# A change to a kernel

A Trainium2 kernel in raw Bass. Each change is traced through the code before it is run; then its result is given, and at the end why.

## The inputs

From the reference program:

~~~python
D_MODEL = 1024
BATCH = 1
SEQ = 1024
DEPTH = 1
CHUNK = 64
GDN_HEADS = 4
GDN_DK = 128
GDN_DV = 128
GDN_CONV = 4
SWA_Q_HEADS = 8
SWA_KV_HEADS = 2
SWA_HEAD_DIM = 64
WINDOW = 128
WIN_CHUNKS = WINDOW // CHUNK
D_MIX = GDN_HEADS * GDN_DV + SWA_Q_HEADS * SWA_HEAD_DIM
GDN_QKV = 2 * GDN_HEADS * GDN_DK + GDN_HEADS * GDN_DV
GDN_Z = GDN_HEADS * GDN_DV
SWA_Q = SWA_Q_HEADS * SWA_HEAD_DIM
SWA_KV = SWA_KV_HEADS * SWA_HEAD_DIM
D_PROJ = GDN_QKV + GDN_Z + 2 * GDN_HEADS + SWA_Q + 2 * SWA_KV
N_GROUPS = 4
EXPERTS_PER_GROUP = 4
N_EXPERTS = N_GROUPS * EXPERTS_PER_GROUP
TOP_K = 2
D_EXPERT = 256
EPS = 1e-6
kernel_name = "hybrid_gdn_swa_sink_hier_moe"
_drawn_inputs = setup_inputs
def setup_inputs(seed: int = 0) -> dict:
    key = jax.random.key(seed)
    ks = jax.random.split(key, 20)
    f32 = jnp.float32
    nrm = lambda k, shape, s: jax.random.normal(k, shape, f32) * s
    dt = jnp.exp(jax.random.uniform(ks[4], (DEPTH, GDN_HEADS), f32, np.log(1e-3), np.log(1e-1)))
    return {
        "x": jax.random.normal(ks[0], (BATCH, SEQ, D_MODEL), f32),
        "attn_norm_g": 1.0 + nrm(ks[1], (DEPTH, D_MODEL), 0.02),
        "w_in": nrm(ks[2], (DEPTH, D_MODEL, D_PROJ), D_MODEL ** -0.5),
        "conv_w": nrm(ks[3], (DEPTH, GDN_CONV, GDN_QKV), GDN_CONV ** -0.5),
        "gdn_a_log": jnp.log(jax.random.uniform(ks[5], (DEPTH, GDN_HEADS), f32, 1.0, 16.0)),
        "gdn_dt_bias": dt + jnp.log(-jnp.expm1(-dt)),
        "gdn_out_norm_g": 1.0 + nrm(ks[6], (DEPTH, GDN_DV), 0.02),
        "swa_q_norm_g": 1.0 + nrm(ks[7], (DEPTH, SWA_HEAD_DIM), 0.02),
        "swa_k_norm_g": 1.0 + nrm(ks[8], (DEPTH, SWA_HEAD_DIM), 0.02),
        "swa_sinks": nrm(ks[9], (DEPTH, SWA_Q_HEADS), 0.5),
        "w_out": nrm(ks[10], (DEPTH, D_MIX, D_MODEL), D_MIX ** -0.5),
        "ffn_norm_g": 1.0 + nrm(ks[11], (DEPTH, D_MODEL), 0.02),
        "w_group": nrm(ks[12], (DEPTH, D_MODEL, N_GROUPS), D_MODEL ** -0.5),
        "b_group": nrm(ks[13], (DEPTH, N_GROUPS), 0.01),
        "w_expert": nrm(ks[14], (DEPTH, D_MODEL, N_EXPERTS), D_MODEL ** -0.5),
        "b_expert": nrm(ks[15], (DEPTH, N_EXPERTS), 0.01),
        "w_gate_up": nrm(ks[16], (DEPTH, N_EXPERTS, D_MODEL, 2 * D_EXPERT), D_MODEL ** -0.5),
        "w_down": nrm(ks[17], (DEPTH, N_EXPERTS, D_EXPERT, D_MODEL), D_EXPERT ** -0.5),
    }
def setup_inputs(seed=0):
    import zlib
    import numpy as np
    out = dict(_drawn_inputs(seed))
    spreads = {}
    factors = {'attn_norm_g': 2.721,
     'gdn_out_norm_g': 13.13,
     'swa_q_norm_g': 8.0,
     'swa_k_norm_g': 8.0,
     'swa_sinks': 8.0,
     'b_group': 64.0,
     'b_expert': 64.0,
     'ffn_norm_g': 8.0}
    for name, (base, spread) in spreads.items():
        noise = np.random.default_rng([zlib.crc32(name.encode()), seed]).standard_normal(out[name].shape)
        drawn = base * np.exp(spread * noise) if base else spread * noise
        out[name] = __import__('jax').numpy.asarray(drawn.astype(out[name].dtype))
    for name, factor in factors.items():
        out[name] = (out[name] * factor).astype(out[name].dtype)
    return out
~~~

## The kernel

This version passes the check below. Parts that the changes do not touch are left out, as marked.

~~~python
from collections import namedtuple
from contextlib import ExitStack
import numpy as np
import concourse.bass as bass
from concourse import mybir
F32 = mybir.dt.float32
I32 = mybir.dt.int32
ALU = mybir.AluOpType
ACT = mybir.ActivationFunctionType
AX_X = mybir.AxisListType.X
P = 128
EPS = 1e-6
D = 1024
T = 1024
NT = T // P
KD = D // P
# ... lines 17 to 33 left out
GROUPS, EPG, NE, DE = 4, 4, 16, 256
# ... lines 35 to 39 left out
RING = 4
# ... lines 41 to 53 left out
def build(nc, x, x_turned, attn_norm_g, w_in, conv_w, a_log, dt_bias, out_norm_g, q_norm_g, k_norm_g, sinks,
          w_out, ffn_norm_g, b_group, b_expert, w_router, w_gate_up, w_down, out, dbg=None):
    with ExitStack() as ctx:
        def sb(name, shape, dt=F32):
            return ctx.enter_context(nc.sbuf_tensor(name, [P] + shape, dt))
        def sems(names, about=""):
            return namedtuple("Signals", names)(*[ctx.enter_context(nc.semaphore(about + n)) for n in names.split()])
        h_mid = nc.dram_tensor("h_mid", [T, D], F32).ap()
        w_sb = sb("w_sb", [KD, DPROJ])
        wo_sb = sb("wo_sb", [KD, D])
# ... lines 64 to 68 left out
        gain1 = sb("gain1", [KD])
        gain2 = sb("gain2", [KD])
# ... lines 71 to 79 left out
        w_rt = sb("w_rt", [KD, QUARTER])
# ... lines 81 to 83 left out
        hT = sb("hT", [KD, P])
        xT = sb("xT", [KD, P])
# ... lines 86 to 93 left out
        kd_vt = sb("kd_vt", [2 * H, P])
        kd, vt = kd_vt[:, 0:H, :], kd_vt[:, H:2 * H, :]
# ... lines 96 to 102 left out
        X = sb("X", [H, P])
# ... lines 104 to 114 left out
        free = w_sb[:, :, :].rearrange("p k n -> p (k n)")
        taken, taken_early = [0], [0]
        def part(*shape, early=False):
            n = int(np.prod(shape))
            whole, used = (xT[:, :, :].rearrange("p k n -> p (k n)"), taken_early) if early else (free, taken)
            a = whole[:, used[0]:used[0] + n]
            used[0] += n
            assert taken[0] <= KD * DPROJ and taken_early[0] <= D
# ... lines 123 to 127 left out
        ring = [(part(KD, 2 * DE), part(DE // P, D)) for _ in range(RING - 1)]
# ... lines 129 to 154 left out
        row_d, gate_d = part(SPILL), part(SPILL)
        none, to_f = part(2 * NE), part(2 * NE)
        slot_rows, half_slots, spill_slots = [part(n).bitcast(I32) for n in (NE, 2 * NE, SPILL)]
        y_mix = sb("y_mix", [D])
        sc = sb("sc", [QH, P])
        pT = sb("pT", [QH, P])
        xr = sc[:, :, :].rearrange("p h n -> p (h n)")
        sc_last = xt[:, :].rearrange("p (h n) -> p h n", n=P)
        def scores(t):
            return sc_last if t == NT - 1 else sc
        def late_banks(t):
            return (pm[0], pm[1]) if t == NT - 2 else (pm[6], pm[7])
        def ya_bank(t):
            return pm[6] if t == NT - 2 else pm[2]
        def halves_turned(t, n):
            return NT - 2 + 2 * (t - NT + 2) + n + 1
        def flat(tile):
            return tile[:, :, :].rearrange("p a b -> p (a b)")
        hg = [flat(qkvT)[:, 0:D], xr, y_mix[:, :]]
        hg_half = [flat(t)[:, n * 512:n * 512 + 512] for t in (XT_qkT, V_S) for n in range(2)]
        hgT = flat(ctmp)[:, 0:D].rearrange("p (k n) -> p k n", n=P)
        hgT_half = [flat(ci)[:, c * 512:c * 512 + 512].rearrange("p (k n) -> p k n", n=P) for c in range(2)]
        h_last = flat(ci)[:, 0:D]
        yo = [tail[:, 0:D], xt[:, :], flat(hT)]
        yo_half = [pqkv[:, n * 512:n * 512 + 512] for n in range(3)] + [flat(kd_vt)[:, 0:512]]
        tnh = flat(X)[:, 0:DE]
# ... lines 181 to 186 stand in the diff
        hot_row = [pqkv[:, u * P:(u + 1) * P] for u in range(12)] + [left[:, u * P:(u + 1) * P] for u in range(4, 8)]
        hot_gate = ([xt[:, u * P:(u + 1) * P] for u in range(8)] + [flat(hT)[:, u * P:(u + 1) * P] for u in range(8)])
        n_gu = KD * 2 * DE
        ring.append((flat(wo_sb)[:, 0:n_gu].rearrange("p (k n) -> p k n", k=KD),
                     flat(wo_sb)[:, n_gu:n_gu + 2 * D].rearrange("p (k n) -> p k n", k=2)))
        yT, hT2, r, o, o2 = pT, pT, vt, X, Y
        pm = [ctx.enter_context(nc.psum_tensor(f"pm{i}", [P, 512], F32)) for i in range(8)]
        def heads(bank, n=P):
            return bank[:, 0:4 * n].rearrange("p (h n) -> p h n", h=4)
        def wide(ap4, n=P):
            return ap4.unsqueeze(2).broadcast_to([P, ap4.shape[1], n])
        L = sems("gain1_loaded consts_loaded masks_made weights_ready dve_consts x_loaded xT_loaded xr_loaded mid_stored")
        half_w_loaded = [ctx.enter_context(nc.semaphore(f"half_w_loaded{c}")) for c in range(2)]
        w_loaded = [ctx.enter_context(nc.semaphore(f"w_loaded{c}")) for c in range(NC_)]
        wo_loaded = ctx.enter_context(nc.semaphore("wo_loaded"))
        F = sems("ssx_ready rstd_ready rstd_spread hT_ready chunk_done chunk_copied halo_ready conv_step"
                 " tap_ready conv_done tanh_ready qkvT_ready swa_squared swa_gained qkn_ready u_ready"
                 " exp_ready ln_ready la_ready tz_ready hz_ready gsz_ready front_step scale_step")
        B = sems("kv_turned q_turned sq_ready vt_ready diff_ready dT_exp"
                 " eg_ready kk_done qk_done aT_ready qkT_ready aTm_ready xT0_ready x0_ready y_done"
                 " y_copied z_done zt_done x_updated xT_updated ks_done r_ready v0_done v_ready o2_done kd_ready s_done s_updated"
                 " o_ready ya_ready swa_turned qT_ready kWin_ready kOld_ready vWin_ready scores_done"
                 " sc_ready p_ready p_turned pT_ready pv_done sums_done g_ready sink_exp yb_ready y_turned yT_ready out_done"
                 " xm_ready ss2_ready hm_ready hm_turned hT2_ready quarters_done quarters_ready logits_done lg_ready back_step late_step")
# ... lines 211 to 217 stand in the diff
        half_moved = [ctx.enter_context(nc.semaphore(f"half_moved{b}")) for b in range(HOUT)]
        w1_loaded, w2_loaded = [[ctx.enter_context(nc.semaphore(f"{n}{b}")) for b in range(RING)]
                                for n in "w1_loaded w2_loaded".split()]
        def uses(p, n):
            return p // n + 1
        def nth(i, c=0):
# ... lines 224 to 229 stand in the diff
            return 4 * i + (2, 3, 4, 1)[part] if i < NE else 2 * NE + 2 * i + part + 1
        def added(i, part):
            if i == NE - 1:
                return 4 * i + part + 1
            return 4 * i + (1, 3, 4, 2)[part] if i < NE else 2 * NE + 2 * i + part + 1
        LEFT, RIGHT, FIRST, SECOND = range(4)
        def down_bank(i, n):
            return pm[0] if i == NE - 1 and n else pm[4]
        block = ctx.enter_context(nc.Block())
        def later(t):
            return not isinstance(t, int) or t > 0
        def run_tiles(start, front, body, late, eng):
            start(0)
            front(0)
            body(0, 1, None, 2)
            for i in range(1, NT - 2):
                body(i, i + 1, i - 1, i + 2)
            body(NT - 2, NT - 1, NT - 3, None)
            body(NT - 1, None, NT - 2, None)
            late(NT - 1)
        @block.sync
        def _(sp):
            sp.dma_start(xt[:, :], x[0, 0:P, :]).then_inc(L.x_loaded, 16)
            sp.dma_start(xT[:, :, :], x_turned[0]).then_inc(L.xT_loaded, 16)
            def load_w(c):
                c0, n = CHUNKS[c]
                k = 0
                if c < 2:
                    k = KD // 2
# ... lines 259 to 270 left out
            def load_x(t):
                if later(t):
                    sp.wait_ge(F.ssx_ready, t)
                    sp.dma_start(xt[:, :], x[0, bass.ts(t, P), :]).then_inc(L.x_loaded, 16)
                    sp.wait_ge(F.hT_ready, 2 * t)
                    sp.dma_start(xT[:, :, :], x_turned[t]).then_inc(L.xT_loaded, 16)
            def load_gate_up(i):
                if i >= RING:
                    sp.wait_ge(M.gu_done, nth(i - RING, 2))
                sp.dma_start(ring[i % RING][0],
                             w_gate_up[0, ORDER[i]].rearrange("(k p) n -> p k n", p=P)).then_inc(w1_loaded[i % RING], 16)
            def load_down(i):
                if i >= RING:
                    sp.wait_ge(M.down_done, product(i - RING, FIRST))
                sp.dma_start(ring[i % RING][1],
# ... lines 286 to 321 left out
            with sp.If(spilled > 2 ** NE - 1):
                sp.wait_ge(R.texp_ready, 1)
                for j in range(SPILL):
                    e = sp.value_load(texp[0:1, j:j + 1], min_val=0, max_val=NE - 1)
                    sp.wait_ge(M.gu_done, nth(NE + j) - 1)
                    sp.dma_start(ring[0][0], w_gate_up[0, bass.ds(e, 1)].rearrange("o (k p) n -> p (o k) n", p=P)
                                 ).then_inc(w1_loaded[0], 16)
                    sp.wait_ge(M.down_done, product(NE + j, LEFT) - 1)
                    sp.dma_start(ring[0][1], w_down[0, bass.ds(e, 1)].rearrange("o (k p) n -> p (o k) n", p=P)
# ... lines 331 to 334 left out
        def _(pe):
            def mm(o_, l_, r_, start=True, stop=True):
                return pe.matmul(o_, lhsT=l_, rhs=r_, start=start, stop=stop, skip_group_check=True)
            def turn(o_, in_):
                return pe.transpose(o_, in_, ident[:, :])
            def keep_busy(bank, n):
                for _ in range(n):
                    mm(bank[:, :], ident[:, :], ident[:, None, :].broadcast_to([P, 4, P]))
# ... lines 343 to 347 left out
            def project(t, c, ks=range(KD)):
                c0, n = CHUNKS[c]
                if ks[0] == 0:
                    if c < 2:
                        pe.wait_ge(F.hT_ready, 2 * t + 1 + c)
# ... lines 353 to 358 left out
                if c < 2 and t == 0:
                    for k0 in (0, KD // 2):
                        if k0:
                            pe.wait_ge(w_loaded[c], 16)
                            pe.wait_ge(F.hT_ready, 2)
                        for h in range(H):
                            for k in range(k0, k0 + KD // 2):
                                ins = mm(pm[FIRST_BANKS[c][h]][:, 0:P], w_sb[:, k, c0 + h * P:c0 + (h + 1) * P],
                                         hT[:, k, :], k == 0, k == KD - 1)
                elif c < 3:
                    for h in range(H):
                        for k in ks:
                            if c == h == 0 and k == KD // 2:
                                pe.wait_ge(F.hT_ready, 2 * t + 2)
                            ins = mm(pm[BANK[c]][:, h * P:(h + 1) * P], w_sb[:, k, c0 + h * P:c0 + (h + 1) * P], hT[:, k, :],
                                     k == 0, k == KD - 1)
                else:
                    for k in ks:
                        ins = mm(pm[BANK[c]][:, 0:n], hT[:, k, :], w_sb[:, k, c0:c0 + n], k == 0, k == KD - 1)
                if ks[-1] == KD - 1:
# ... lines 379 to 388 left out
            def turn_y(t):
                pe.wait_ge(B.ya_ready, t + 1)
                pe.wait_ge(B.yb_ready, t + 1)
                for k in range(KD):
                    ins = turn(pm[6 + k // 4][:, (k % 4) * P:(k % 4 + 1) * P], y_mix[:, k * P:(k + 1) * P])
                ins.then_inc(B.y_turned, 1)
            def out_half(t, n, ks=range(KD), first=0, last=KD - 1):
# ... lines 396 to 399 left out
            def turn_xm(t):
                for n in range(2):
                    pe.wait_ge(B.xm_ready, 2 * t + n + 1)
                    for k in range(4):
                        ins = turn(late_banks(t)[n][:, k * P:(k + 1) * P], xr[:, (4 * n + k) * P:(4 * n + k + 1) * P])
                    ins.then_inc(B.hm_turned, 1)
            def logits(t):
                for k in range(KD):
# ... lines 408 to 428 left out
            def turn_kv(t):
# ... lines 430 to 435 left out
                for h in range(H):
                    turn(pm[2][:, h * P:(h + 1) * P], qkvT[:, H + h, :])
                for h in range(H):
                    ins = turn(pm[3][:, h * P:(h + 1) * P], qkvT[:, 2 * H + h, :])
# ... lines 440 to 445 left out
            def turn_g(t):
                pe.wait_ge(B.g_ready, t + 1)
                for h in range(H):
                    ins = turn(pm[5][:, h * P:(h + 1) * P], bs[:, 12 + h:13 + h].broadcast_to([P, P]))
                ins.then_inc(B.sums_done, 1)
            def window_rows(t):
                pe.wait_ge(B.yb_ready, t + 1)
                for k in range(4, KD):
                    ins = turn(pm[7][:, (k % 4) * P:(k % 4 + 1) * P], y_mix[:, k * P:(k + 1) * P])
# ... lines 455 to 458 left out
                out_half(t, 0, range(4, KD), 4, 3)
                if t == NT - 2:
# ... lines 461 to 464 left out
                    out_half(t, 1, range(6, KD), 4, 3)
                else:
                    out_half(t, 1, range(4, KD), 4, 3)
                pe.wait_ge(B.ya_ready, t + 1)
                for k in range(4):
                    ins = turn(ya_bank(t)[:, k * P:(k + 1) * P], y_mix[:, k * P:(k + 1) * P])
# ... lines 471 to 480 left out
            def body(t, nx, pv, nn):
# ... lines 482 to 485 left out
                def ahead(c, ks=range(KD)):
# ... lines 487 to 502 left out
                if pv is not None and nx is not None:
# ... lines 504 to 506 left out
                    out_half(pv, 0, range(3, KD))
# ... lines 508 to 534 left out
                for l in range(n):
# ... lines 536 to 564 left out
                    elif l == 2:
# ... lines 566 to 568 left out
                        for g in range(GRP):
                            turn(pm[6][:, g * P:(g + 1) * P],
                                 qkn[:, KVH * g:KVH * g + KVH, :].rearrange("p h d -> p (h d)"))
                        turn(pm[7][:, 0:P], qkn[:, QH:QH + KVH, :].rearrange("p h d -> p (h d)")).then_inc(B.swa_turned, 1)
                        pe.wait_ge(B.r_ready, t + 1)
                        for h in range(H):
                            ins = turn(pm[4][:, h * P:(h + 1) * P], qkvT[:, h, :])
                        ins.then_inc(B.q_turned, 1)
                    elif l == 3:
                        ahead(3, range(4, KD))
                        ahead(4, range(0, 2))
                    elif l == 4:
                        ahead(4, range(2, KD))
                    elif l == 5:
                        pe.wait_ge(B.p_ready, t + 1)
                        for h in range(QH):
                            ins = turn(pm[6 + h // 4][:, (h % 4) * P:(h % 4 + 1) * P], scores(t)[:, h, :])
# ... lines 586 to 637 left out
                ahead(5, range(4, KD))
# ... lines 639 to 691 left out
            def nothing(bank):
                return pe.transpose(bank[LO, 0:CH], eye[LO, :], ident[LO, LO])
            def if_filled(i, c, bank, products, signal):
                e = ORDER[i]
                with pe.If((spilled, thirds)[c] % 2 ** (e + 1) > 2 ** e - 1):
                    products().then_inc(signal, 1)
                with pe.Else():
                    nothing(bank).then_inc(signal, 1)
            def if_filled_both(i, banks, free, products, signal):
                e = ORDER[i]
                free(0)
                with pe.If(spilled % 2 ** (e + 1) > 2 ** e - 1):
                    products(0).then_inc(signal, 1)
                    free(1)
                    with pe.If(thirds % 2 ** (e + 1) > 2 ** e - 1):
                        products(1).then_inc(signal, 1)
                    with pe.Else():
                        nothing(banks[1]).then_inc(signal, 1)
                with pe.Else():
                    nothing(banks[0]).then_inc(signal, 2)
            def weights(i):
                return (0, NE // RING + i - NE) if i >= NE else (i % RING, i // RING)
            def turn_rows(i):
                pe.wait_ge(gathered[i % IN], 16 * uses(i, IN))
                if i == NE:
                    pe.wait_ge(M.y_ready, added(i - 1, RIGHT))
                if i:
                    pe.wait_ge(M.hT_ready, rows_copied(i, 0) - 2)
                for k in range(KD):
                    ins = turn(pm[k // 4][:, (k % 4) * P:(k % 4 + 1) * P], hg[i % IN][:, k * P:(k + 1) * P])
                ins.then_inc(M.turned, 1)
            def turn_halves(i):
                def products(c):
                    u = 2 * i + c
                    pe.wait_ge(half_gathered[u % HIN], 16 * uses(u, HIN))
                    for k in range(4):
                        ins = turn(pm[c][:, k * P:(k + 1) * P], hg_half[u % HIN][:, k * P:(k + 1) * P])
                    return ins
                if_filled_both(i, pm[0:2], lambda c: None, products, M.turned)
            def gate_up(i):
                w, n = weights(i)
                bank = pm[2 + i % 2]
# ... lines 734 to 752 stand in the diff
                            ins = mm(pm[6 + c][half, :], hgT_half[c][:, k, half], ring[w][0][:, 4 * d + k, :], k == 0, k == 3)
                    return ins
# ... lines 755 to 771 stand in the diff
                    pe.wait_ge(M.y_ready, added(i, LEFT))
                for k in range(DE // P):
                    ins = mm(down_bank(i, n)[:, :], gluT[i % 2][:, k, :], ring[w][1][:, k, n * 512:(n + 1) * 512], k == 0, k == 1)
                ins.then_inc(M.down_done, 1)
            def down_half(i, c):
# ... lines 777 to 783 stand in the diff
                    pe.wait_ge(R.table_ready, 1)
                def products():
                    for k in range(DE // P):
                        for n, half in enumerate(HALVES):
                            ins = mm(bank[half, :], gluT_half[c][:, k, :], ring[w][1][:, k, n * 512:(n + 1) * 512], k == 0, k == 1)
                    return ins
                if_filled(i, c, bank, products, M.down_done)
            keep_busy(pm[3], 1)
            turn_rows(0)
            keep_busy(pm[3], 1)
            for i in range(NE + 1):
                if i < NE:
                    gate_up(i)
                if i < NE:
                    turn_halves(i)
                if i == 0:
                    sum_gates()
                if i == NE:
                    down(i - 1, 0)
                    down(i - 1, 1)
                    down_half(i - 1, 0)
                    down_half(i - 1, 1)
                    continue
                if i:
                    down_half(i - 1, 1)
                    down(i - 1, 0)
                gate_up_halves(i)
                if i == 0:
# ... lines 812 to 817 stand in the diff
                combine(i)
            with pe.If(spilled > 2 ** NE - 1):
# ... lines 820 to 825 stand in the diff
        def _(act):
            def square_x(t):
                act.wait_ge(L.x_loaded, 16 * t + 16)
                act.activation(pT[:, :, :], xt[:, :].rearrange("p (k n) -> p k n", n=P), ACT.Square,
                               accum_out=fs[:, 0:1]).then_inc(F.ssx_ready, 1)
            def copy_chunk(t, c):
                c0, n = CHUNKS[c]
                act.wait_ge(F.chunk_done, 6 * t + c + 1)
                if c < 3:
                    if c == 0:
                        act.wait_ge(F.halo_ready, t + 1)
                    if t == 0 and c < 2:
                        for h in range(H):
                            ins = act.activation(ci[:, H * c + h, HALO:HALO + P], pm[FIRST_BANKS[c][h]][:, 0:P], ACT.Copy)
                    else:
                        ins = act.activation(ci[:, H * c:H * c + H, HALO:HALO + P], heads(pm[BANK[c]]), ACT.Copy)
                    ins.then_inc(F.chunk_copied, 1)
                    return
                if c == 3 and later(t):
                    act.wait_ge(F.gsz_ready, t)
                    act.wait_ge(F.qkn_ready, t)
                    act.wait_ge(F.la_ready, t)
                    act.wait_ge(B.vWin_ready, t)
                act.activation(tail[:, c0 - 3 * HP:c0 - 3 * HP + n], pm[BANK[c]][:, 0:n], ACT.Copy).then_inc(F.chunk_copied, 1)
            def first_tap(t):
                for i in range(3 * H):
                    ins = act.activation(cv[:, i, :], ci[:, i, 0:P], ACT.Copy, scale=cw[:, 0, i:i + 1])
# ... lines 853 to 870 left out
            def silu(t):
                act.wait_ge(F.conv_done, t + 1)
                act.activation(ctmp[:, :, :], cv[:, :, :], ACT.Tanh).then_inc(F.tanh_ready, 1)
            def sum_squares(turned, to):
                for h in range(H):
                    ins = act.activation(ctmp[:, 2 * H + h, :], turned[:, h * P:(h + 1) * P], ACT.Square,
# ... lines 877 to 894 left out
            def copy_yT(t):
                act.wait_ge(B.y_turned, t + 1)
                act.activation(yT[:, 0:4, :], heads(pm[6]), ACT.Copy)
                act.activation(yT[:, 4:8, :], heads(pm[7]), ACT.Copy).then_inc(B.yT_ready, 1)
# ... lines 899 to 901 left out
            def copy_quarters(t):
                act.wait_ge(B.quarters_done, t + 1)
                act.activation(lg_sums[:, :], late_banks(t)[0][:, 0:P], ACT.Copy).then_inc(B.quarters_ready, 1)
            def copy_yb(t):
                act.wait_ge(B.y_turned, halves_turned(t, 0))
                act.activation(yT[:, 4:8, :], heads(pm[7]), ACT.Copy).then_inc(B.yT_ready, 1)
            def copy_ya(t):
                act.wait_ge(B.y_turned, halves_turned(t, 1))
                act.activation(yT[:, 0:4, :], heads(ya_bank(t)), ACT.Copy).then_inc(B.yT_ready, 1)
            def late(t):
                copy_yb(t)
                act.wait_ge(B.back_step, LAST_ROOTS)
                act.activation(h_last, xr, ACT.Copy, scale=fs[:, 46:47]).then_inc(B.hm_ready, 1)
# ... lines 915 to 918 left out
                act.activation(y_mix[:, :], xr, ACT.Copy, scale=bs[:, 89:90]).then_inc(B.hm_ready, 1)
            def body(t, nx, pv, nn):
# ... lines 921 to 928 left out
                act.activation(vt[:, :, :], heads(pm[3]), ACT.Copy).then_inc(B.vt_ready, 1)
# ... lines 930 to 939 left out
                for l in range(len(LEVELS)):
                    act.wait_ge(B.y_done, 6 * t + l + 1)
                    rows_ = HI if l == len(LEVELS) - 1 else slice(0, P)
                    act.activation(Yd[rows_], heads(pm[3], CH)[rows_], ACT.Copy).then_inc(B.y_copied, 1)
# ... lines 944 to 948 left out
                    if l == 2:
                        act.wait_ge(B.swa_turned, t + 1)
                        act.activation(qT[:, :, :], heads(pm[6]), ACT.Copy).then_inc(B.qT_ready, 1)
                        act.wait_ge(B.kOld_ready, t + 1)
                        act.activation(kWin[:, 0:3:2, :], pm[7][:, 0:P].rearrange("p (a b) -> p a b", a=2),
                                       ACT.Copy).then_inc(B.kWin_ready, 1)
# ... lines 955 to 971 left out
                act.activation(pT[:, 0:4, :], heads(pm[6]), ACT.Copy)
                act.activation(pT[:, 4:8, :], heads(pm[7]), ACT.Copy).then_inc(B.pT_ready, 1)
# ... lines 974 to 980 left out
                if nx is None:
# ... lines 982 to 984 left out
                    act.activation(rank.rearrange("p t e -> p (t e)"), pm[1][:, 0:AHEAD * NE],
                                   ACT.Copy).then_inc(A.rank_ready, 1)
# ... lines 987 to 994 left out
                        (g_out, out_norm_g.broadcast_to([P, P])),
                        (dtb, dt_bias.broadcast_to([P, H])),
                        (sink, sinks.broadcast_to([P, QH])),
                        (gqk[:, 0:DH], q_norm_g.broadcast_to([P, DH])),
                        (gqk[:, DH:2 * DH], k_norm_g.broadcast_to([P, DH])),
                        (gain2[:, :], ffn_norm_g),
                        (b_rt[:, 0:GROUPS], b_group.broadcast_to([P, GROUPS])),
                        (b_rt[:, GROUPS:NL], b_expert.broadcast_to([P, NE])),
                        (w_rt[:, :, :], w_router)):
                    act.dma_start(dst, src).then_inc(L.consts_loaded, 16)
            def start(t):
                act.dma_start(gain1[:, :], attn_norm_g).then_inc(L.gain1_loaded, 16)
                square_x(t)
                load_consts()
            def gate_hot(u):
                act.activation(hot_gate[u], hot_row[u], ACT.Copy,
                               scale=gate_by_row[:, u // NT, u % NT:u % NT + 1]).then_inc(R.gate_hots, 1)
            run_tiles(start, front, body, late, act)
            act.wait_ge(A.hots, TOPK * AHEAD + 1)
            for u in EARLY_HOTS:
                gate_hot(u)
            act.wait_ge(R.exp_in, 1)
            act.activation(ex[:, AHEAD:NT, :], ex[:, AHEAD:NT, :], ACT.Exp).then_inc(R.exp_out, 1)
            act.wait_ge(R.hots, len(LATE_HOTS) + 1)
            for u in LATE_HOTS:
                gate_hot(u)
# ... lines 1021 to 1037 stand in the diff
            for i in range(NE):
# ... lines 1039 to 1049 stand in the diff
                count = [0]
                def step(ins):
                    count[0] += 1
                    ins.then_inc(sem, 1)
                    v.wait_ge(sem, per * t + more + count[0])
                return step, count
            def rsqrt(step, y, a, tmp, src, scale, plus=None):
                if plus is None:
                    step(v.tensor_scalar(a, src, scale, EPS, ALU.mult, ALU.add))
                else:
                    step(v.scalar_tensor_tensor(a, src, scale, plus, ALU.mult, ALU.add))
                roots(step, y, a, tmp)
            def roots(step, y, a, tmp):
                step(v.tensor_scalar(y.bitcast(I32), a.bitcast(I32), 1, None, ALU.logical_shift_right))
                step(v.tensor_scalar(y.bitcast(I32), y.bitcast(I32), -1, RSQRT_MAGIC, ALU.mult, ALU.add))
                for _i in range(3):
                    step(v.tensor_tensor(tmp, y, y, ALU.mult))
                    step(v.scalar_tensor_tensor(tmp, tmp, -0.5, a, ALU.mult, ALU.mult))
                    step(v.scalar_tensor_tensor(y, tmp, 1.5, y, ALU.add, ALU.mult))
            def rsqrt_one(step, y, a, tmp, src, scale):
                step(v.tensor_scalar(a, src, scale, EPS, ALU.mult, ALU.add))
                step(v.tensor_scalar(y.bitcast(I32), a.bitcast(I32), 1, None, ALU.logical_shift_right))
                step(v.tensor_scalar(y.bitcast(I32), y.bitcast(I32), -1, RSQRT_MAGIC, ALU.mult, ALU.add))
                for c in (1, -2):
                    step(v.scalar_tensor_tensor(tmp, y, a, y, ALU.mult, ALU.mult))
                    step(v.scalar_tensor_tensor(y, tmp, -3.0 * c * c, y, ALU.add, ALU.mult))
                c = 16
# ... lines 1077 to 1160 left out
            class Front:
# ... lines 1162 to 1177 left out
                def copy_hT(self):
# ... lines 1179 to 1182 left out
                    for b in range(2):
                        v.tensor_tensor(hT[:, 4 * b:4 * b + 4, :], xT[:, 4 * b:4 * b + 4, :],
                                        pm[2][:, 0:P].unsqueeze(1).broadcast_to([P, 4, P]), ALU.mult).then_inc(F.hT_ready, 1)
# ... lines 1186 to 1224 left out
                def silu(self):
                    v.wait_ge(F.tanh_ready, self.t + 1)
# ... lines 1227 to 1517 left out
            def copy_rows(i):
                v.wait_ge(M.turned, nth(i))
                if i:
                    v.wait_ge(M.gu_done, nth(i - 1))
                for n in range(2):
                    v.tensor_tensor(hgT[:, 4 * n:4 * n + 4, :], heads(pm[n]), wide(gain2[:, 4 * n:4 * n + 4]),
                                    ALU.mult).then_inc(M.hT_ready, 1)
# ... lines 1525 to 1560 left out
                tt(past, spill_to.unsqueeze(1).broadcast_to([P, SPILL, NE]), over_last(iota_f[:, 0:SPILL], NE), ALU.is_le)
                step(v.tensor_reduce(texp_f, past, AX_X, ALU.add))
                step(v.tensor_scalar(base_f, texp_f, float(NE - 1), None, ALU.min))
                v.tensor_copy(texp, base_f).then_inc(R.texp_ready, 1)
                v.wait_ge(R.texp_ready, 1)
                tt(past, past, spill_to.unsqueeze(1).broadcast_to([P, SPILL, NE]), ALU.mult)
                step(v.tensor_reduce(base_f, past, AX_X, ALU.max))
                tt(comb_f, iota_f[:, 2:SPILL + 2], base_f, ALU.subtract)
                step(v.scalar_tensor_tensor(comb_f, comb_f, float(NE), texp_f, ALU.mult, ALU.add))
                step(v.tensor_scalar(texp_f, texp_f, NE - 0.5, 1000.0, ALU.is_gt, ALU.mult))
                tt(comb_f, comb_f, texp_f, ALU.add)
                for j in range(0, SPILL, 4):
                    n = min(4, SPILL - j)
                    tt(sel_eq[:, 0:n, :], iota_f.unsqueeze(1).broadcast_to([P, n, P]), over_last(comb_f[:, j:j + n], P),
                       ALU.is_equal)
                    for src, dst in ((0, row_d), (1, gate_d)):
                        tt(sel_in[:, 0:n, :], sel_eq[:, 0:n, :], table[:, src:src + 1, :].broadcast_to([P, n, P]), ALU.mult)
                        step(v.tensor_reduce(dst[:, j:j + n], sel_in[:, 0:n, :], AX_X, ALU.add))
                rows_of(row_d, SPILL, spill_slots).then_inc(R.spill_ready, 1)
            by_half = gain2.rearrange("p (d k) -> p k d", d=2).unsqueeze(3).broadcast_to([P, 4, 2, CH])
            def copy_half(i, c):
                v.wait_ge(M.turned, nth(i, c + 1))
                if i:
                    v.wait_ge(M.gu_done, nth(i - 1, c + 1))
                v.tensor_tensor(hgT_half[c].rearrange("p k (d n) -> p k d n", d=2),
                                heads(pm[c]).rearrange("p k (d n) -> p k d n", d=2), by_half,
                                ALU.mult).then_inc(M.hT_ready, 1)
# ... lines 1588 to 1599 stand in the diff
                    v.wait_ge(M.down_done, product(i - 1, FIRST + c))
                t = tnh_half[c]
# ... lines 1602 to 1608 stand in the diff
                v.wait_ge(y_moved[i % OUT], 32 * uses(i, OUT) - 16)
                v.wait_ge(M.down_done, product(i, n))
                v.scalar_tensor_tensor(y, down_bank(i, n)[:, :], gate, y, ALU.mult, ALU.add).then_inc(M.y_ready, 1)
            def add_half(i, c):
                u, e = 2 * i + c, NE * c + ORDER[i]
                v.wait_ge(half_moved[u % HOUT], 32 * uses(u, HOUT) - 16)
                v.wait_ge(M.down_done, product(i, FIRST + c))
                bank = (pm[5], pm[2 + i % 2])[c]
                v.scalar_tensor_tensor(yo_half[u % HOUT], bank[:, :], gate_h[:, e:e + 1], yo_half[u % HOUT], ALU.mult,
                                       ALU.add).then_inc(M.y_ready, 1)
            spilled = v.value_load(full[0:1, 0:1], min_val=0, max_val=2 ** (NE + 1) - 1)
            for i in range(NE + 1):
                if i < NE:
                    copy_half(i, 0)
                    copy_half(i, 1)
                if i == 0:
                    v.wait_ge(R.gates_summed, 1)
                    v.tensor_copy(table[:, 1, :], pm[5][:, 0:P]).then_inc(R.table_ready, 1)
                    v.wait_ge(R.gates_summed, 2)
                    v.tensor_copy(gate_h, pm[5][:, P:P + 2 * NE]).then_inc(R.table_ready, 1)
                if i == NE - 1:
                    swiglu(i)
                if i == NE:
                    add_out(i - 1, 0)
                    add_out(i - 1, 1)
                    add_half(i - 1, 0)
                    add_half(i - 1, 1)
                    continue
                if i:
# ... lines 1638 to 1652 stand in the diff
                    copy_rows(i)
                    swiglu(i)
                    add_out(i, 0)
                    add_out(i, 1)
        @block.gpsimd
        def _(g):
            made = ctx.enter_context(nc.semaphore("pool_made"))
            count = [0]
            def step(ins):
                count[0] += 1
                ins.then_inc(made, 1)
                g.wait_ge(made, count[0])
            def select(m, pattern, base, cm, op=ALU.is_ge, fill=0.0):
                step(g.affine_select(out=m, in_=m, pattern=pattern, compare_op=op, fill=fill, base=base,
                                     channel_multiplier=cm))
            step(g.memset(ones[:, :], 1.0))
            step(g.memset(ident[:, :], 0.0))
            g.affine_select(out=ident[:, :], in_=ident[:, :], pattern=[[-1, P]], compare_op=ALU.not_equal, fill=1.0,
                            base=0, channel_multiplier=1).then_inc(L.masks_made, 1)
            g.wait_ge(L.masks_made, 1)
            step(g.memset(upper[:, :], 1.0))
            select(upper[:, :], [[1, P]], 0, -1)
            step(g.memset(XT[:, :, :], 0.0))
            for n, s_ in enumerate([1] + LEVELS[:-1]):
                step(g.memset(full_mask, 1.0))
                m = full_mask.rearrange("p (b r) -> p b r", r=2 * s_)
# ... lines 1679 to 1718 left out
            def body(t, nx, pv, nn):
# ... lines 1720 to 1731 left out
                if t == NT - 2:
                    g.wait_ge(F.hT_ready, 2 * NT)
# ... lines 1734 to 1765 left out
            def gather(i):
                if i >= IN:
                    g.wait_ge(gathered[i % IN], 16 * uses(i - IN, IN))
                    g.wait_ge(M.turned, nth(i - IN))
                g.indirect_dma_start(hg[i % IN], None, h_mid, slots(i),
                                     bounds_check=T - 1, oob_is_err=False).then_inc(gathered[i % IN], 16)
            def gather_half(i, c):
                u = 2 * i + c
                if u >= HIN:
                    g.wait_ge(half_gathered[u % HIN], 16 * uses(u - HIN, HIN))
                    g.wait_ge(M.turned, nth(i - HIN // 2, c + 1))
# ... lines 1777 to 1795 left out
            def scatter(i):
                g.wait_ge(M.y_ready, added(i, RIGHT))
                g.indirect_dma_start(out[0], slots(i), yo[i % OUT], None,
                                     bounds_check=T - 1, oob_is_err=False).then_inc(y_moved[i % OUT], 16)
            def scatter_half(i, c):
                u = 2 * i + c
                g.wait_ge(M.y_ready, added(i, FIRST + c))
# ... lines 1803 to 1841 left out
def laid_out(inputs):
    by_row = {"x_turned": np.asarray(inputs["x"])[0].reshape(NT, P, KD, P).transpose(0, 3, 2, 1)}
    for name in ("attn_norm_g", "ffn_norm_g"):
        by_row[name] = np.asarray(inputs[name]).reshape(KD, P).T
    by_row["conv_w"] = np.asarray(inputs["conv_w"]).reshape(KW * 3 * H, P).T
    routes = np.concatenate([np.asarray(inputs["w_group"]), np.asarray(inputs["w_expert"])], axis=2)
    by_row["w_router"] = np.pad(routes.reshape(KD, P, NL).transpose(1, 0, 2), ((0, 0), (0, 0), (0, QUARTER - NL)))
# ... lines 1849 to 1862 left out
~~~

## The check

Each version is built for the chip and then run in the instruction-level simulator with its race detector on. The run must end, and the outputs must be finite and agree with the reference within bounds. A version can fail by a data race, a semaphore race, a deadlock, NaN or inf, wrong values, a read of memory that it has not written, or a refusal by the build. The simulator fills memory that was never written with NaN and refuses most reads of bytes that still belong to an earlier tile.

## Change 1, to the kernel above

~~~diff
--- before.py
+++ after.py
@@ -181,6 +181,7 @@
         tnh_half = [flat(X)[:, DE + c * P:DE + c * P + P] for c in range(2)]
         gluT = [Y[:, 2 * b:2 * b + 2, :] for b in range(2)]
         gluT_half = [flat(ctmp)[:, D + c * P:D + c * P + P].rearrange("p (k n) -> p k n", n=CH) for c in range(2)]
+        glu = flat(kd_vt)[:, 512:512 + DE]
         sums = [flat(gsz), qkn[:, 0:8, :].rearrange("p h n -> p (h n)")]
         sel_eq, sel_in = [flat(t)[:, 0:4 * P].rearrange("p (j n) -> p j n", j=4) for t in (V, S)]
         hot_mod = [more[:, u * P:(u + 1) * P] for u in range(8)] + [flat(ci)[:, u * P:(u + 1) * P] for u in range(8, 12)] + [left[:, u * P:(u + 1) * P] for u in range(4)]
@@ -211,7 +212,7 @@
         R = sems("iotas route_step exp_in exp_out picks counts hots gate_hots rows_summed gates_summed rows_ready halves_ready"
                  " table_ready ready texp_ready spill_ready", "route_")
         A = sems("exp_in exp_out picks ranked rank_ready hots", "ahead_")
-        M = sems("turned hT_ready gu_done summed combined tanh_ready glu_step gluT_ready down_done y_ready", "slots_")
+        M = sems("turned hT_ready gu_done banks_copied rearranged tanh_ready glu_step glu_ready down_done y_ready", "slots_")
         gathered = [ctx.enter_context(nc.semaphore(f"gathered{b}")) for b in range(IN)]
         half_gathered = [ctx.enter_context(nc.semaphore(f"half_gathered{b}")) for b in range(HIN)]
         y_moved = [ctx.enter_context(nc.semaphore(f"y_moved{b}")) for b in range(OUT)]
@@ -224,6 +225,8 @@
             return 3 * i + c + 1 if i < NE else 2 * NE + i + 1
         def rows_copied(i, c=0):
             return 4 * i + c + 2 if i < NE else 2 * NE + 2 * i + 2
+        def bank_copied(i):
+            return 3 * i + 3 if i < NE else 2 * NE + i + 1
         def product(i, part):
             if i == NE - 1:
                 return 4 * i + part + 1
@@ -734,19 +737,22 @@
                 pe.wait_ge(w1_loaded[w], 16 * n + 16)
                 pe.wait_ge(M.hT_ready, rows_copied(i))
                 if i > 1:
-                    pe.wait_ge(M.gluT_ready, nth(i - 2))
+                    pe.wait_ge(M.banks_copied, bank_copied(i - 2))
                     pe.wait_ge(M.y_ready, added(min(i, NE + 1) - 2, SECOND))
-                for c in range(2 * DE // P):
-                    for k in range(KD):
-                        ins = mm(bank[:, c * P:(c + 1) * P], ring[w][0][:, k, c * P:(c + 1) * P], hgT[:, k, :],
-                                 k == 0, k == KD - 1)
+                for k in range(KD):
+                    ins = mm(bank[:, :], hgT[:, k, :], ring[w][0][:, k, :], k == 0, k == KD - 1)
                 ins.then_inc(M.gu_done, 1)
+            def turn_glu(i):
+                pe.wait_ge(M.glu_ready, nth(i))
+                for k in range(DE // P):
+                    ins = turn(pm[2 + i % 2][:, k * P:(k + 1) * P], glu[:, k * P:(k + 1) * P])
+                ins.then_inc(M.rearranged, 1)
             def gate_up_halves(i):
                 w, n = weights(i)
                 def free(c):
                     pe.wait_ge(M.hT_ready, rows_copied(i, c + 1))
                     if i:
-                        pe.wait_ge(M.gluT_ready, nth(i - 1, c + 1))
+                        pe.wait_ge(M.glu_ready, nth(i - 1, c + 1))
                 def products(c):
                     for k in range(4):
                         for d, half in enumerate(HALVES):
@@ -755,17 +761,17 @@
                 if_filled_both(i, pm[6:8], free, products, M.gu_done)
             def combine(i):
                 def free(c):
-                    pe.wait_ge(M.summed, 2 * i + c + 1)
+                    pe.wait_ge(M.banks_copied, 3 * i + c + 1)
                 def products(c):
                     for k in range(4):
                         ins = mm(pm[6 + c][:, k * CH:(k + 1) * CH], sums[c][:, k * P:(k + 1) * P], eye[:, :])
                     return ins
-                if_filled_both(i, pm[6:8], free, products, M.combined)
+                if_filled_both(i, pm[6:8], free, products, M.rearranged)
             def down(i, n):
                 w, m = weights(i)
                 if n == 0:
                     pe.wait_ge(w2_loaded[w], 16 * m + 16)
-                    pe.wait_ge(M.gluT_ready, nth(i))
+                    pe.wait_ge(M.banks_copied, bank_copied(i))
                     if i:
                         pe.wait_ge(M.y_ready, added(i - 1, RIGHT))
                 elif i != NE - 1:
@@ -777,7 +783,9 @@
                 w, m = weights(i)
                 bank = (pm[5], pm[2 + i % 2])[c]
                 pe.wait_ge(w2_loaded[w], 16 * m + 16)
-                pe.wait_ge(M.gluT_ready, nth(i, c + 1))
+                pe.wait_ge(M.glu_ready, nth(i, c + 1))
+                if c == 1:
+                    pe.wait_ge(M.banks_copied, bank_copied(i))
                 if i and c == 0:
                     pe.wait_ge(M.y_ready, added(i - 1, FIRST))
                 if i == 0 and c == 0:
@@ -812,6 +820,7 @@
                     sum_half_gates()
                 if i + 1 < NE:
                     turn_rows(i + 1)
+                turn_glu(i)
                 if i:
                     down(i - 1, 1)
                     down_half(i - 1, 0)
@@ -820,6 +829,7 @@
                 for i in range(NE, NE + SPILL):
                     turn_rows(i)
                     gate_up(i)
+                    turn_glu(i)
                     down(i, 0)
                     down(i, 1)
         @block.scalar
@@ -1021,17 +1031,23 @@
             def gate_tanh(i):
                 act.wait_ge(M.gu_done, nth(i))
                 if i:
-                    act.wait_ge(M.gluT_ready, nth(i - 1))
+                    act.wait_ge(M.glu_ready, nth(i - 1))
                 act.activation(tnh, pm[2 + i % 2][:, 0:DE], ACT.Tanh, scale=0.5).then_inc(M.tanh_ready, 1)
+            def copy_glu(i):
+                act.wait_ge(M.rearranged, nth(i))
+                if i > 1:
+                    act.wait_ge(M.down_done, product(i - 2, RIGHT))
+                act.activation(gluT[i % 2].rearrange("p k n -> p (k n)"), pm[2 + i % 2][:, 0:DE],
+                               ACT.Copy).then_inc(M.banks_copied, 1)
             def copy_sums(i, c):
                 act.wait_ge(M.gu_done, nth(i, c + 1))
                 if i:
-                    act.wait_ge(M.combined, 2 * i + c - 1)
-                act.activation(sums[c], pm[6 + c][:, :], ACT.Copy).then_inc(M.summed, 1)
+                    act.wait_ge(M.rearranged, nth(i - 1, c + 1))
+                act.activation(sums[c], pm[6 + c][:, :], ACT.Copy).then_inc(M.banks_copied, 1)
             def half_tanh(i, c):
-                act.wait_ge(M.combined, 2 * i + c + 1)
+                act.wait_ge(M.rearranged, nth(i, c + 1))
                 if i:
-                    act.wait_ge(M.gluT_ready, nth(i - 1, c + 1))
+                    act.wait_ge(M.glu_ready, nth(i - 1, c + 1))
                 act.activation(tnh_half[c], pm[6 + c][:, 0:P], ACT.Tanh, scale=0.5).then_inc(M.tanh_ready, 1)
             act.wait_ge(R.ready, 1)
             spilled = act.value_load(full[0:1, 0:1], min_val=0, max_val=2 ** (NE + 1) - 1)
@@ -1039,11 +1055,13 @@
                 gate_tanh(i)
                 for c in range(2):
                     copy_sums(i, c)
+                copy_glu(i)
                 for c in range(2):
                     half_tanh(i, c)
             with act.If(spilled > 2 ** NE - 1):
                 for i in range(NE, NE + SPILL):
                     gate_tanh(i)
+                    copy_glu(i)
         @block.vector
         def _(v):
             def stepper(sem, t, per, more=0):
@@ -1588,12 +1606,11 @@
             def swiglu(i):
                 bank = pm[2 + i % 2]
                 v.wait_ge(M.tanh_ready, nth(i))
-                if i > 1:
-                    v.wait_ge(M.down_done, product(i - 2, RIGHT))
+                if i:
+                    v.wait_ge(M.rearranged, nth(i - 1))
                 v.scalar_tensor_tensor(tnh, tnh, 1.0, bank[:, 0:DE], ALU.add, ALU.mult).then_inc(M.glu_step, 1)
                 v.wait_ge(M.glu_step, nth(i))
-                v.scalar_tensor_tensor(gluT[i % 2].rearrange("p k n -> p (k n)"), tnh, 0.5, bank[:, DE:2 * DE], ALU.mult,
-                                       ALU.mult).then_inc(M.gluT_ready, 1)
+                v.scalar_tensor_tensor(glu, tnh, 0.5, bank[:, DE:2 * DE], ALU.mult, ALU.mult).then_inc(M.glu_ready, 1)
             def half_swiglu(i, c):
                 v.wait_ge(M.tanh_ready, nth(i, c + 1))
                 if i:
@@ -1602,7 +1619,7 @@
                 v.scalar_tensor_tensor(t, t, 1.0, pm[6 + c][:, 0:P], ALU.add, ALU.mult).then_inc(M.glu_step, 1)
                 v.wait_ge(M.glu_step, nth(i, c + 1))
                 v.scalar_tensor_tensor(gluT_half[c].rearrange("p k n -> p (k n)"), t, 0.5, pm[6 + c][:, P:2 * P], ALU.mult,
-                                       ALU.mult).then_inc(M.gluT_ready, 1)
+                                       ALU.mult).then_inc(M.glu_ready, 1)
             def add_out(i, n):
                 y = yo[i % OUT][:, n * 512:n * 512 + 512]
                 gate = table[:, 1, ORDER[i]:ORDER[i] + 1] if i < NE else gate_d[:, i - NE:i - NE + 1]
@@ -1638,15 +1655,13 @@
                     add_out(i - 1, 0)
                     add_half(i - 1, 1)
                 if i + 1 < NE:
+                    swiglu(i)
                     copy_rows(i + 1)
                 if i:
                     add_out(i - 1, 1)
                     add_half(i - 1, 0)
-                if i < NE:
-                    if i < NE - 1:
-                        swiglu(i)
-                    half_swiglu(i, 0)
-                    half_swiglu(i, 1)
+                half_swiglu(i, 0)
+                half_swiglu(i, 1)
             with v.If(spilled > 2 ** NE - 1):
                 spill_rows()
                 for i in range(NE, NE + SPILL):
~~~

### Trace

**Step 1. The hunks, in order.**
- `glu`: new view, columns 512 to 767 of `kd_vt`, the first half of `vt`.
- `M`: `summed`, `combined`, `gluT_ready` go; `banks_copied`, `rearranged`, `glu_ready` come.
- `bank_copied(i)`: 3i+3, or 2·NE+i+1 from i = NE.
- `gate_up`: eight matmuls with `hgT` stationary and 512 weight columns moving; its wait becomes `banks_copied`. New `turn_glu` transposes `glu` into `pm[2 + i % 2]`. `gate_up_halves` waits `glu_ready`.
- `combine`, `down`, `down_half`: renamed signals; `down_half` gains a `banks_copied` wait for c = 1.
- PE loops: `turn_glu(i)` added in both.
- ACT: new `copy_glu` writes `gluT`; the other waits are renamed; both loops gain it.
- DVE: `swiglu` writes `glu`, waits `rearranged`, loses the `down_done` wait. The main loop moves `swiglu(i)` before `copy_rows(i + 1)`.

**Step 2. Arithmetic and operands.** `mm(bank[:, :], hgT[:, k, :], ring[w][0][:, k, :], ...)` contracts 128 model rows and gives [128 slots, 512], exactly one 2 KiB fp32 bank. Columns 0:256 are gate and 256:512 up, as `gate_tanh` and `swiglu` read them. `glu` is [slots, 256]. `turn_glu` places block k's transpose at columns k·128, giving [expert column, slot]; `copy_glu` lays 0:256 flat into `gluT`'s [2, 128]. `down` takes `gluT[:, k, :]` as lhsT against `ring[w][1][:, k, ...]`, so the contraction matches. Start at k == 0 opens the one accumulation group in the bank, so the PSUM page's rule on `first_mm` clearing another open group is not touched. `swiglu` has one PSUM tensor input per instruction, legal for DVE. The values agree with the old layout.

**Step 3. Does each count have one meaning?**
- `banks_copied` is raised by ACT only, in the order `copy_sums(i,0)`, `copy_sums(i,1)`, `copy_glu(i)`: 3i+1, 3i+2, 3i+3. `combine` waits 3i+c+1 and `bank_copied(i)` is 3i+3.
- `rearranged` is raised by PE only: `turn_glu(i)` 3i+1, then `combine(i)` 3i+2 and 3i+3. `nothing(banks[0]).then_inc(signal, 2)` keeps the total.
- `glu_ready` is raised by DVE only: `swiglu(i)`, then the halves.

At i = 15 the last values are 48. In the spill, NE+j gives 49+j for `nth` and for `bank_copied`, with one increment per trip. No other engine raises these, so no wait can be met by a foreign increment.

**Step 4. Is `pm[2 + i % 2]` handed over without a gap?** Trip i = 5 uses `pm[3]`.
- `gate_up(5)` waits `banks_copied` 12 (`copy_glu(3)`) and `added(3, SECOND)`, the last DVE read of that bank.
- `gate_tanh(5)` reads after `gu_done` 16; `swiglu(5)` reads after `tanh_ready` 16.
- `turn_glu(5)` overwrites 0:256 after `glu_ready` 16, raised by the instruction that last reads the up half; DVE is FIFO and the first read is ordered by `glu_step`.
- `copy_glu(5)` reads after `rearranged` 16, and `down_half(5,1)` writes after `banks_copied` 18.

Every change of engine has a completion wait, so no two engines meet in the bank.

**Step 5. `pm[6]` and `pm[7]`.** `gate_up_halves(i)` follows `half_swiglu(i-1,c)` through `glu_ready`; `copy_sums` follows `gu_done`; `combine` follows `banks_copied`; `half_tanh` follows `rearranged`. An unfilled expert skips `free(1)`, and `rearranged` may then reach 3i+3 before `copy_sums(i,1)`. That path writes only `banks[0]`, and ACT runs that copy before `half_tanh(i,1)`. The skipped wait guards nothing that is written.

**Step 6. SBUF reuse.** `glu`: `swiglu(i)` waits `rearranged` nth(i-1), the completion of `turn_glu(i-1)`. `tnh`: `gate_tanh(i)` waits `glu_ready` nth(i-1). `sums[c]`: `copy_sums(i,c)` waits `rearranged` nth(i-1, c+1), the right combine. `gluT[i % 2]`: the wait taken from DVE returns in `copy_glu` as `product(i - 2, RIGHT)`; its reader `down(i,0)` waits `bank_copied(i)`. The halves kept their own `down_done` wait. `hgT` is rewritten only after `gu_done` nth(i-1) in `copy_rows(i)`.

**Step 7. First writes of moved places.** `glu` shares bytes with `vt` and `r`, which belong to the mixer tiles. `yo_half`'s fourth buffer is `flat(kd_vt)[:, 0:512]`, ending where `glu` starts, so no scatter touches it. All 256 columns are written by `swiglu` before `turn_glu`. `gluT` was in `Y` before; only the writer changed, and `copy_glu(0)` follows DVE through `glu_ready` and PE through `rearranged`. Whether an omitted line aliases `kd_vt` columns 512:768 during the expert phase cannot be seen.

**Step 8. Can the new order lock?** Trip 0: PE runs `gate_up(0)`, `turn_halves(0)`, both gate sums, `gate_up_halves(0)` and `turn_rows(1)` (needs `hT_ready` 4, copied rows and halves of 0), then waits for `swiglu(0)`. DVE reaches that after `copy_half` and the two table copies; ACT supplies `gate_tanh(0)`. PE then does `combine(0)` when ACT has done `copy_sums`. `copy_glu(0)` and `half_tanh` follow.

Trip 5: PE passes `down_half(4,1)` and `down(4,0)` before `turn_glu(5)`. DVE's `add_out(4,0)` and `add_half(4,1)` need just those, then `swiglu(5)` runs. `add_out(4,1)` needs `down(4,1)`, issued after `turn_glu(5)`. `copy_glu(5)` needs `down(3,1)`, issued in trip 4.

Trip 15: `swiglu(15)` runs ahead of the adds, needing only `gate_tanh(15)` and `turn_glu(14)`; `if i + 1 < NE` does not repeat it. Trip 16 waits `banks_copied` 48, all raised in ACT's trip 15. No cycle appears.

**Step 9. Last expert and spill.** `down(15,1)` writes `pm[0]`, whose DVE reader `copy_half(15,0)` precedes `swiglu(15)`, hence `turn_glu(15)` and `copy_glu(15)`. For i = 16, `gate_up` takes `pm[2]` after expert 14's copy and SECOND add; i = 17 takes `pm[3]` after `added(15, SECOND)`; i = 18 waits `banks_copied` 49, `copy_glu(16)`. `copy_glu(18)` waits `product(16, RIGHT)` = 66, the second product of slot 16. PE, ACT and DVE each have one matching call per trip.

**Step 10. Could an unused slot spread bad values through the new transpose?** `turn_rows` already passes the same rows through such a transpose; finite rows give finite `glu`. This adds no new source of NaN.

**Step 11. Forecast.** No fault was found on the printed lines. The riskiest new access is `turn_glu` overwriting the bank that `swiglu` reads, closed by `pe.wait_ge(M.glu_ready, nth(i))`, with `copy_glu` to `down_half(i,1)` closed by `pe.wait_ge(M.banks_copied, bank_copied(i))`. The remaining doubt is an unseen user of `kd_vt`'s upper half. The version should pass.

Verdict before the run: it passes the check (chance of passing: 88 in 100).

### Result

The version passed the check. It also gave the right result on a Trainium2 chip.

## Why change 1 passed

A near version deadlocked:

~~~text
DeadlockException: Deadlock detected!
simulate(): machine quiescent with 19 timeline(s) still parked — deadlock:
  Core 0: PE waits for DVE, DVE waits for PE.
  The program has branches, so an instruction said to be still to come may never run.
  Core 0: PE is stuck at I-4066 (Matmult, kernel.py:342): slots_glu_ready (Sem230) is 3 and must be >= 4. DVE I-10322 (TensorScalarPtr, kernel.py:1613) would add 1, but comes 5 instructions after I-10314, where DVE is stuck; 56 more instructions would add to it.
[cut]
~~~

From that version to this one:

~~~diff
--- before.py
+++ after.py
@@ -1656,13 +1656,11 @@
                     add_half(i - 1, 1)
                 if i + 1 < NE:
+                    swiglu(i)
                     copy_rows(i + 1)
                 if i:
                     add_out(i - 1, 1)
                     add_half(i - 1, 0)
-                if i < NE:
-                    if i < NE - 1:
-                        swiglu(i)
-                    half_swiglu(i, 0)
-                    half_swiglu(i, 1)
+                half_swiglu(i, 0)
+                half_swiglu(i, 1)
             with v.If(spilled > 2 ** NE - 1):
                 spill_rows()
~~~

The easiest place to break is the crossing order of PE and DVE within one expert. PE issues `turn_glu(i)` before `down(i - 1, 1)`. `turn_glu(i)` waits `M.glu_ready` at `nth(i)`, which the second instruction of `swiglu(i)` raises. DVE's `add_out(i - 1, 1)` waits for the product of `down(i - 1, 1)`. DVE must therefore issue `swiglu(i)` before that add, and the line `swiglu(i)` above `copy_rows(i + 1)` does so. For expert 15 the call under `if i == NE - 1` does so.

The near version kept `swiglu(i)` after `add_out(i - 1, 1)`. Its run stopped with `slots_glu_ready` 3 where 4 is needed. Three is `swiglu(0)` and its two halves; four is `nth(1)`, so PE stands in `turn_glu(1)`. The increment lies behind I-10314, where DVE is stuck: likely `add_out(0, 1)`, waiting for `down(0, 1)`, which PE has not reached. The message gives PE waiting for DVE and DVE for PE, but the wait at I-10314 is cut. The rule comes from the code: each engine's waits block everything behind them in its stream.

The trace in hindsight. The forecast was right. Step 8 decided it: in trip 5 it put `swiglu(5)` before `add_out(4,1)`, which needs `down(4,1)`, issued after `turn_glu(5)`. The near version issued `swiglu(i)` after that add, which closed the cycle at expert 1.

Step 8 is false where it says the adds "need just those": `add_out(4,0)` also waits `y_moved[i % OUT]`, and `add_half(4,1)` also waits `half_moved[u % HOUT]`. Neither closes a cycle in the run. Its list for trip 0 also puts both gate sums before `gate_up_halves(0)`, while `sum_half_gates()` comes after it; this order closes no cycle either.

The recounted values 12, 16, 18, 48, 49 and 66 hold. Step 7 left open an unseen user of `kd_vt` columns 512 to 767; the simulator pass and the right result on the chip show no harm in those runs.

To carry over. When a change adds a producer step for one engine between two existing waits of another, list both engines' issue order for one middle trip. Check that the instruction raising the new signal comes before any wait served by work behind the new step.
